# A change to a kernel

A Trainium2 kernel in raw Bass. Each change is traced through the code before it is run; then its result is given, and at the end why.

## The inputs

From the reference program:

~~~python
D_MODEL = 1024
BATCH = 1
SEQ = 512
DEPTH = 1
CTX_LEN = 256
GRID_W = 64
N_MIXERS = 3
ALPHA = (2 * DEPTH) ** 0.25
BETA = (8 * DEPTH) ** -0.25
LN_EPS = 1e-6
RMS_EPS = 1e-6
N_MOD = 6
FFN_HIDDEN = -(-8 * D_MODEL // (3 * 256)) * 256
POOL_WINDOWS = (2, 4, 8, 16)
N_POOL_GROUPS = len(POOL_WINDOWS)
POOL_GROUP_DIM = D_MODEL // N_POOL_GROUPS
HGRN_HEAD_DIM = 128
HGRN_HEADS = D_MODEL // HGRN_HEAD_DIM
HGRN_CHUNK = 64
NA_HEAD_DIM = 64
NA_HEADS = D_MODEL // NA_HEAD_DIM
NA_ROWS = 8
NA_COLS = 16
NA_QBLOCK = 16
NA_KBAND = 32
N_POOL_LAYERS = len(range(0, DEPTH, N_MIXERS))
N_HGRN_LAYERS = len(range(1, DEPTH, N_MIXERS))
N_NA_LAYERS = len(range(2, DEPTH, N_MIXERS))
DEPTH_2 = 2
N_MIXERS_2 = 2
N_MLA_LAYERS = (DEPTH_2 + 1) // N_MIXERS_2
N_HYENA_LAYERS = DEPTH_2 // N_MIXERS_2
MLA_HEADS = 8
QK_NOPE_DIM = 128
QK_ROPE_DIM = 64
V_HEAD_DIM = 128
Q_LORA_RANK = 384
KV_LORA_RANK = 256
MLA_IN_DIM = Q_LORA_RANK + KV_LORA_RANK + QK_ROPE_DIM
ROPE_THETA = 10000.0
def setup_inputs(seed=0):
    out = dict(first_inputs(seed))
    for name, value in second_inputs(seed + 1).items():
        if name != "x":
            out[name + "_2"] = value
    return out
def setup_inputs(seed=0):
    import zlib
    import numpy as np
    out = dict(_drawn_inputs(seed))
    spreads = {}
    factors = {'pool_scale': 8.0,
     'mla_g_q_2': 8.0,
     'mla_g_kv_2': 8.0,
     'hy_freq_2': 3.381,
     'ln2_g_2': 2.762,
     'hy_d_bias_2': 2.853,
     'ln2_b_2': 5.025}
    for name, (base, spread) in spreads.items():
        noise = np.random.default_rng([zlib.crc32(name.encode()), seed]).standard_normal(out[name].shape)
        drawn = base * np.exp(spread * noise) if base else spread * noise
        out[name] = __import__('jax').numpy.asarray(drawn.astype(out[name].dtype))
    for name, factor in factors.items():
        out[name] = (out[name] * factor).astype(out[name].dtype)
    return out
~~~

## The kernel

This version passes the check below. Parts that the changes do not touch are left out, as marked.

~~~python
import math
from contextlib import ExitStack, contextmanager
import numpy as np
import concourse.bass as bass
from concourse import mybir
F32 = mybir.dt.float32
F32R = mybir.dt.float32r
I32 = mybir.dt.int32
ACT = mybir.ActivationFunctionType
ALU = mybir.AluOpType
AX_X = mybir.AxisListType.X
P = 128
T = 512
D = 1024
KD = D // P
# ... lines 16 to 23 left out
HALF = T // 2
# ... lines 25 to 55 left out
class Val:
    def __init__(self, const, step=0):
        self.const, self.step = const, step
    def __add__(self, n):
        return Val(self.const + n, self.step)
    def __mul__(self, n):
        return Val(self.const * n, self.step * n)
    def half(self):
        assert self.step % 2 == 0
        return Val(self.const // 2, self.step // 2)
    def of(self, loop_index):
        return self.const if not self.step else loop_index * self.step + self.const
class Token:
    def __init__(self, count, val):
        self.count, self.val = count, val
    def before(self):
        assert self.val.step
        return Token(self.count, self.val + -self.val.step)
class Count:
    def __init__(self, handle):
        self.handle, self.val = handle, Val(0)
    def did(self, instruction, by=1):
        instruction.then_inc(self.handle, by)
        self.val = self.val + by
        return Token(self, self.val)
class Program:
# ... lines 82 to 90 left out
    def sb(self, ctx, name, shape, dt=F32):
        return ctx.enter_context(self.nc.sbuf_tensor(name, shape, dt))
    def wait(self, engine, *tokens):
        for t in tokens:
            if t is not None:
                engine.wait_ge(t.count.handle, t.val.of(self.index))
# ... lines 97 to 108 left out
def build_program(nc, a, out):
    ctx = ExitStack()
    with ctx:
        p = Program(nc, ctx)
        PE, SC, VE, GP, SP = nc.tensor, nc.scalar, nc.vector, nc.gpsimd, nc.sync
        pe, act, dve, pool, used = p.pe, p.act, p.dve, p.pool, p.used
        wait = p.wait
        X = p.sb(ctx, "x_residual", [P, KD, T])
        AH = p.sb(ctx, "act_hi", [P, KD, T], F32R)
        AL = p.sb(ctx, "act_lo", [P, KD, T], F32R)
# ... lines 119 to 124 left out
        AFF = p.sb(ctx, "affine", [P, 7, 2, KD])
        ident = p.sb(ctx, "identity", [P, P])
# ... lines 127 to 131 left out
        ps = ctx.enter_context(nc.psum_tensor("ps", [P, 8, 512], F32))
        def par(name, k=0):
            at, n = PARAMS[name]
            assert k < n
            return PV[:, at + k:at + k + 1]
# ... lines 137 to 139 left out
        def f32(ap):
            return ap.bitcast(F32)
# ... lines 142 to 145 left out
        def mm3(o, lh, ll, rh, rl, start, stop, **kw):
            PE.matmul(o, lh, rh, start=start, stop=False, **kw)
            PE.matmul(o, lh, rl, start=False, stop=False, **kw)
            return PE.matmul(o, ll, rh, start=False, stop=stop, **kw)
        stream = a["w_stream"]
        def fetch(c):
            if c.step == 0 and c.const >= N_CHUNKS:
                return
            slot = c.const % 2
            if c.const >= 2:
                wait(SP, Token(p.lo_done, c + -1))
            src = stream[c.const] if not c.step else stream[bass.ds(c.of(p.index), 1)].rearrange("a p n -> (a p) n")
            p.raw[slot].did(SP.dma_start(WR[:, slot, :], src), 16)
        def split(c):
            if c.step == 0 and c.const >= N_CHUNKS:
                return
            slot = c.const % 2
            landed = Token(p.raw[slot], c.half() * 16 + 16)
            if c.const >= 2:
                wait(SC, Token(used, c + -1))
            wait(SC, landed)
            p.hi_done.did(SC.activation(WH[:, slot, :], WR[:, slot, :], ACT.Copy))
            wait(GP, Token(p.hi_done, c + 1))
# ... lines 169 to 173 left out
        def take(c):
# ... lines 175 to 177 left out
            wait(PE, Token(p.lo_done, c + 1))
            slot = c.const % 2
# ... lines 180 to 205 left out
        with s1:
            MC = 3
            MW = p.sb(s1, "mod_ring", [P, 4, KD, MC * P])
# ... lines 209 to 229 left out
            s_spec = p.count("filter_io")
# ... lines 231 to 239 left out
            wait(VE, cleared, Token(mod_used, Val(4)))
            wait(SC, Token(mod_used, Val(4)))
# ... lines 242 to 276 left out
            wait(GP, th)
            tab_done = pool.did(GP.tensor_tensor(tabl[:, :, :], tabr, f32(tabh[:, :, :]), ALU.subtract))
            def modulate(first, ring):
                for slot in range(2):
                    transfer = first + slot
                    wait(SP, Token(mod_used, transfer + 1))
# ... lines 283 to 285 left out
                for k in range(KD):
                    for slot in range(2):
                        src, dst = MW[:, ring + slot, k, :], macc[:, slot, :]
                        if k == 0:
                            wait(VE, Token(s_mod[ring + slot], s_mod[ring + slot].val),
                                 Token(mod_summed, first + (slot + 1)))
                            ins = VE.tensor_scalar(dst, src, sc[:, 0:1], None, ALU.mult)
                        else:
                            wait(VE, t[slot])
# ... lines 295 to 300 left out
            def mod_sum(transfer, slot):
                wait(PE, Token(mod_used, transfer + 5))
# ... lines 303 to 310 left out
            wait(SP, fsd_done)
            for k in range(KD):
                got_x = s_x.did(SP.dma_start(X[:, k, :], a["xT"][k * P:(k + 1) * P, :]), 16)
            with p.loop(2, rises, extra=[s_spec, mod_used, mod_summed, *s_mod]) as order:
                stored = Token(s_spec, s_spec.val)
                butterfly = Token(dve, dve.val)
                got_before = Token(pe, pe.val)
                for n in range(2):
                    for kind in range(2):
                        unit = 2 * n + kind
                        for q in range(4):
                            if q == 3:
                                wait(PE, butterfly)
# ... lines 324 to 327 left out
                        wait(GP, got_before)
# ... lines 329 to 337 left out
                        for q in range(4):
                            engine, count = (GP, pool) if q % 2 == 0 else (VE, dve)
                            wait(engine, his[q])
# ... lines 341 to 356 left out
                        for f, banks in enumerate(((4, 5), (6, 3))):
# ... lines 358 to 362 left out
                            butterfly = dve.did(VE.tensor_tensor(kspec[:, f, 2 * kind + 1, :], ps[:, banks[0], :],
                                                                 odd[:, f, :], ALU.subtract))
                    wait(SC, butterfly)
                    for f in range(2):
                        dst = a["spectra"][bass.ds(order, 1), n, f].rearrange("a p c t -> (a p) c t")
                        stored = s_spec.did(SC.dma_start(dst, kspec[:, f, :, :]), 16)
            spectra_stored = s_spec.val
            wait(VE, Token(mod_summed, mod_summed.val))
# ... lines 371 to 388 left out
        def layer_norm(tag, arrived, mean_by_sum, eps, to_a, keep, next_chunk):
            st = ExitStack()
            with st:
                sq = p.sb(st, f"{tag}_squares", [P, 4, T])
                var = p.sb(st, f"{tag}_variance", [P, T])
                val = p.sb(st, f"{tag}_values", [P, KD, T])
# ... lines 395 to 397 left out
                if mean_by_sum:
                    wait(PE, arrived[-1], made_ones)
                    ins = PE.matmul(ps[:, 0, :], mean_w[:, :], x_sum[:, :], start=True, stop=True)
                else:
                    for k in range(KD):
                        wait(PE, arrived[k])
# ... lines 404 to 422 left out
                wait(GP, t)
# ... lines 424 to 431 left out
                ready, scaled = [], []
# ... lines 433 to 435 left out
                if to_a is None:
                    for k in range(KD):
                        wait(SC, scale(k, gain, val[:, k, :]))
# ... lines 439 to 453 left out
                for k in range(KD):
# ... lines 455 to 458 left out
                    else:
                        wait(SC, scale(k, keep[0], X[:, k, :]))
                        act.did(SC.activation(X[:, k, :], X[:, k, :], ACT.Identity, bias=keep[1][:, k:k + 1]))
                return ready
        def settle(*engines):
            for engine in engines:
                wait(engine, *(Token(c, c.val) for c in (pe, act, dve, pool)))
# ... lines 466 to 474 left out
        def split_act(dst_hi, dst_lo, src, ready, hi_by=None):
            wait(VE, ready)
            hi = dve.did(VE.tensor_copy(dst_hi, src))
            wait(VE, hi)
            return dve.did(VE.tensor_tensor(dst_lo, src, f32(dst_hi), ALU.subtract))
# ... lines 480 to 485 left out
        def ffn(tag, up, down, conv, a_ready, gate_col):
            st = ExitStack()
            with st:
# ... lines 489 to 532 left out
                def moved(tok, step_):
                    return Token(tok.count, Val(tok.val.const, step_[tok.count]))
# ... lines 535 to 545 left out
                def ended(tok):
                    return Token(tok.count, Val(tok.val.const + n * tok.val.step))
                finish_second(Val(KF - 1), 1, ended(a1[2]), ended(a1[3]))
                hidden_done = Token(dve, dve.val)
                base_d = FIRST_CHUNK[down]
                def down_chunk(c, k, first, last_):
                    wh, wl = take(c)
                    for m in range(KD):
                        ins = mm3(ps[:, m, :], wh[:, m, :], wl[:, m, :], tile(HH, k), tile(HL, k), first, last_)
                        if last_:
                            banks.append(pe.did(ins))
# ... lines 557 to 568 left out
                arrived = []
                for m in range(KD):
                    wait(VE, banks[m])
                    factor = gate_col[:, m:m + 1] if gate_col is not None else 1.0
                    arrived.append(dve.did(VE.scalar_tensor_tensor(out=X[:, m, :], in0=ps[:, m, :], scalar=factor,
                                                                   in1=X[:, m, :], op0=ALU.mult, op1=ALU.add)))
                return arrived
        def out_linear(layer, rh, rl, tiles):
            base = FIRST_CHUNK[layer]
            def one(c, m, s, first):
                wh, wl = take(c)
                out_bank = tile(ps, m)
                for k in range(KD):
                    if first:
                        wait(PE, tiles[k])
                    ins = mm3(out_bank, wh[:, k, :], wl[:, k, :], rh[:, k, :], rl[:, k, :], k == 0, k == KD - 1)
                done = used.did(ins)
                wait(VE, done)
                t = dve.did(VE.tensor_tensor(tile(X, m), tile(X, m), out_bank, ALU.add))
                wait(VE, t)
                if first:
                    return dve.did(VE.tensor_copy(x_sum[:, :], tile(X, m)))
                return dve.did(VE.tensor_tensor(x_sum[:, :], x_sum[:, :], tile(X, m), ALU.add))
            one(Val(base), Val(0), 0, True)
            one(Val(base + 1), Val(1), 1, False)
            with p.loop(KD // 2 - 1, per(2, dve=4)):
                for s in range(2):
                    t = one(Val(base + 2 + s, 2), Val(2 + s, 2), s, False)
            return [Token(dve, dve.val)]
        wait(SP, tab_done)
# ... lines 599 to 601 left out
        s2 = ExitStack()
        with s2:
# ... lines 604 to 609 left out
            for engine in (VE, SC, GP):
                wait(engine, Token(mod_summed, mod_summed.val))
            settle(VE, SC, GP)
# ... lines 613 to 615 left out
            wait(GP, got_x, got_decay, stage1_dve, clear)
# ... lines 617 to 619 left out
            def window_sum(engine, count, bufs, k, w, t):
                steps = w.bit_length() - 1
                src, lo, hi, width, at = hx[:, k, :], 1, 0, 2, steps % 2
                low_edge, high_edge = 1, L
                while True:
                    dst = bufs[at % 2]
                    wait(engine, t)
                    t = count.did(engine.tensor_tensor(dst[:, low_edge:high_edge],
                                                       src[:, low_edge - lo:high_edge - lo],
                                                       src[:, low_edge + hi:high_edge + hi], ALU.add))
                    if width == w:
                        return dst, t
                    src, lo, hi = dst, width // 2, width // 2
                    low_edge, high_edge = low_edge + lo, high_edge - hi
                    width, at = 2 * width, at + 1
            inputs = {}
            for k in (0, 1, 4, 2, 3, 5, 6, 7):
                t = dve.did(VE.tensor_scalar(hx[:, k, PAD:PAD + T], X[:, k, :], AFF[:, 0, 0, k:k + 1],
                                             MOD[:, k:k + 1], ALU.mult, ALU.add))
                inputs[k] = t
                wait(SC, t)
                scaled[k] = act.did(SC.activation(X[:, k, :], X[:, k, :], ACT.Copy, scale=ALPHA_1))
            def finish_pool(k, total, t, sub_engine, sub_count):
                w = POOL_WINDOWS[k // 2]
                wait(VE, t)
                inside = dve.did(VE.scalar_tensor_tensor(out=df[:, k, :], in0=total[:, PAD:PAD + T], scalar=1.0 / w,
                                                         in1=hx[:, k, PAD:PAD + T], op0=ALU.mult,
                                                         op1=ALU.subtract))
                sides = ((slice(0, PAD), slice(PAD, 2 * PAD)), (slice(T - PAD, T), slice(T, T + PAD)))
                for side, (cols, at) in enumerate(sides):
                    u = dve.did(VE.tensor_tensor(edge[:, 2 * (k // 4) + side, :], total[:, at],
                                                 icnt[:, k // 2, side * PAD:(side + 1) * PAD], ALU.mult))
                for side, (cols, at) in enumerate(sides):
                    wait(VE, u, inside)
                    t = dve.did(VE.tensor_tensor(df[:, k, cols], edge[:, 2 * (k // 4) + side, :], hx[:, k, at],
                                                 ALU.subtract))
                wait(SC, t)
                hi = act.did(SC.activation(AH[:, k, :], df[:, k, :], ACT.Copy))
                wait(sub_engine, hi)
                lows[k] = sub_count.did(sub_engine.tensor_tensor(AL[:, k, :], df[:, k, :], f32(AH[:, k, :]),
                                                                 ALU.subtract))
            narrow = {}
            for k in range(4):
                wait(GP, narrow[k - 1][1] if k else None)
                narrow[k] = window_sum(GP, pool, (scratch_n[:, 0, :], sums_n[:, k, :]), k, POOL_WINDOWS[k // 2],
                                       inputs[k])
            for k in range(4):
                wait(VE, Token(dve, dve.val))
                total, t = window_sum(VE, dve, (scratch_w[:, 0, :], scratch_w[:, 1, :]), 4 + k,
                                      POOL_WINDOWS[2 + k // 2], inputs[4 + k])
                finish_pool(k, *narrow[k], GP, pool)
                finish_pool(4 + k, total, t, VE, dve)
            arrived = []
            for cc in range(2):
                wh, wl = take(Val(cc))
                for g2 in range(2):
                    g = 2 * cc + g2
                    wait(PE, lows[2 * g], lows[2 * g + 1])
                    for m in range(2):
                        for k in range(2):
                            b = (g2 * 2 + m) * 2 + k
                            ins = mm3(ps[:, 2 * g + m, :], wh[:, b, :], wl[:, b, :], AH[:, 2 * g + k, :],
                                      AL[:, 2 * g + k, :], k == 0, k == 1)
                done = used.did(ins)
                wait(VE, done)
                for m in range(4 * cc, 4 * cc + 4):
                    wait(VE, scaled[m])
                    arrived.append(dve.did(VE.scalar_tensor_tensor(out=X[:, m, :], in0=ps[:, m, :],
                                                                   scalar=AFF[:, 0, 1, m:m + 1], in1=X[:, m, :],
                                                                   op0=ALU.mult, op1=ALU.add)))
        ready = layer_norm("n0", arrived, False, EPS_1, (AFF[:, 1, 0, :], AFF[:, 1, 1, :]),
                           (AFF[:, 2, 0, :], AFF[:, 2, 1, :]), FIRST_CHUNK["up_1"])
        for engine in (VE, SC):
            wait(engine, Token(s_spec, s_spec.val))
        arrived = ffn("f0", "up_1", "down_1", None, ready, G2)
        ready = layer_norm("n1", arrived, False, EPS_1, (par_all("ln_g1"), par_all("ln_b1")),
                           (ALPHA_2, AFF[:, 3, 1, :]), FIRST_CHUNK["mla_in"])
        s4 = ExitStack()
        with s4:
# ... lines 699 to 713 left out
            PTH = p.sb(s4, "probs_t_hi", [P, 4, T], F32R)
            PTL = p.sb(s4, "probs_t_lo", [P, 4, T], F32R)
            sm = p.sb(s4, "softmax_stats", [P, 4, 4])
            with ExitStack() as s4a:
                LAT = p.sb(s4a, "latents", [P, 6, T])
# ... lines 719 to 721 left out
            OH = p.sb(s4, "heads_hi", [P, HEADS, T], F32R)
            OL = p.sb(s4, "heads_lo", [P, HEADS, T], F32R)
            s_rope = p.count("rope")
            settle(SP, VE, SC)
            s_rope.did(SP.dma_start(swap[:, :], a["rope_swap"]), 16)
            s_rope.did(SP.dma_start(rc[:, :], a["rope_consts"]), 16)
            got_rope = s_rope.did(SP.dma_start(posi, a["positions"].broadcast_to([P, T])), 16)
# ... lines 729 to 739 left out
            from_quarter = dve.did(VE.tensor_scalar(turns, turns, -1.0, math.pi / 2, ALU.mult, ALU.add))
            def split_kept(dst_hi, dst_lo, src, ready_tok):
                wait(SC, ready_tok)
                hi = act.did(SC.activation(dst_hi, src, ACT.Copy))
                wait(VE, hi)
                return dve.did(VE.tensor_tensor(dst_lo, src, f32(dst_hi), ALU.subtract))
            base = FIRST_CHUNK["mla_in"]
            lat, squared, summed = [], [], []
            def sum_squares(m):
# ... lines 749 to 754 left out
                summed.append(pe.did(ins))
            def inverse_rms(g, rank):
                wait(VE, summed[-1])
                t = dve.did(VE.tensor_scalar(stat[:, 2 * g, :], ps[:, 6 + g, 0:4], 1.0 / rank, EPS_RMS,
                                             ALU.mult, ALU.add))
                wait(GP, t)
                return pool.did(GP.tensor_tensor(stat[:, 2 * g + 1, :], stat[:, 2 * g, :], minus_half[:, :], ALU.pow))
            def normalise(g, tiles, gains, inverse):
                wait(PE, inverse, lat[4 * g])
                for q in range(4):
                    ins = PE.matmul(ps[:, 4 * g, q * P:(q + 1) * P], stat[:, 2 * g + 1, q:q + 1].broadcast_to([P, P]),
                                    ident[:, :], start=True, stop=True, skip_group_check=True)
                wait(VE, pe.did(ins))
                toks = []
                for i, m in enumerate(tiles):
                    wait(VE, lat[m])
                    toks.append(dve.did(VE.scalar_tensor_tensor(out=LAT[:, m, :], in0=LAT[:, m, :],
                                                                scalar=par(gains, i), in1=ps[:, 4 * g, :],
                                                                op0=ALU.mult, op1=ALU.mult)))
                return toks
            first_two = take_two(Val(base), ready)
            for m in range(6):
                if m < 2:
                    done = first_two[m]
                else:
                    wh, wl = take(Val(base + m))
                    for k in range(KD):
                        ins = mm3(ps[:, m, :], wh[:, k, :], wl[:, k, :], AH[:, k, :], AL[:, k, :],
# ... lines 783 to 785 left out
                lat.append(act.did(SC.activation(LAT[:, m, :], ps[:, m, :], ACT.Copy)))
# ... lines 787 to 791 left out
                if m < KQ + KKV:
                    wait(SC, lat[m], summed[m - 2] if m >= 2 else None)
                    squared.append(act.did(SC.activation(sq2[:, m % 2, :], LAT[:, m, :], ACT.Square)))
# ... lines 795 to 805 left out
            inputs = [split_kept(AH[:, m, :], AL[:, m, :], LAT[:, m, :], scaled_q[m]) for m in range(KQ)]
            inverse_kv = inverse_rms(1, RKV)
            def swap_halves(bank, src, raw):
                wait(PE, raw, got_rope)
                return pe.did(PE.matmul(ps[:, bank, :], swap[:, :], src, start=True, stop=True))
            def rotate(bank, src, swapped, dst_hi, dst_lo):
                wait(VE, swapped, signed)
                t2 = dve.did(VE.tensor_tensor(W1[:, :], sinv[:, :], ps[:, bank, :], ALU.mult))
                wait(VE, cosine)
                t3 = dve.did(VE.tensor_tensor(src, src, cosv[:, :], ALU.mult))
                wait(VE, t2, t3)
                t4 = dve.did(VE.tensor_tensor(src, src, W1[:, :], ALU.add))
                return t2, split_act(dst_hi, dst_lo, src, t4)
            swapped = swap_halves(5, LAT[:, 5, :], lat[5])
            scaled_kv = normalise(1, range(KQ, KQ + KKV), "g_kv", inverse_kv)
            inputs += [split_kept(AH[:, m, :], AL[:, m, :], LAT[:, m, :], scaled_kv[m - KQ])
                       for m in range(KQ, KQ + KKV)]
            _, k_rope = rotate(5, LAT[:, 5, :], swapped, krh[:, :], krl[:, :])
            wait(PE, *inputs[:KQ])
            base = FIRST_CHUNK["mla_heads"]
            def head_group(g, base_c):
                before_act, before_dve = act.val, dve.val
                def keep(dst_hi, dst_lo, bank, done):
                    wait(SC, done)
                    hi = act.did(SC.activation(dst_hi, ps[:, bank, :], ACT.Copy))
                    wait(VE, hi)
                    return dve.did(VE.tensor_tensor(dst_lo, ps[:, bank, :], f32(dst_hi), ALU.subtract))
                q_kept, raw = [], []
                wait(PE, Token(act, before_act + -6))
                for ch in range(4):
# ... lines 836 to 839 left out
                    for i, m in enumerate(tiles_of):
                        for k in range(KQ):
                            b = i * KQ + k
                            ins = mm3(ps[:, m, :], wh[:, b, :], wl[:, b, :], AH[:, k, :], AL[:, k, :],
                                      k == 0, k == KQ - 1)
                    done = used.did(ins)
                    for m in tiles_of:
                        if ch < 2:
                            q_kept.append(keep(QH[:, m, :], QL[:, m, :], m, done))
                        else:
                            wait(SC, done, Token(dve, before_dve))
                            raw.append(act.did(SC.activation(W0[:, m - 4, :], ps[:, m, :], ACT.Copy)))
                wait(PE, Token(dve, before_dve))
# ... lines 853 to 856 left out
                for h in range(4):
                    for k in range(KKV):
                        ins = mm3(ps[:, h, :], wh[:, h * KKV + k, :], wl[:, h * KKV + k, :], AH[:, KQ + k, :],
                                  AL[:, KQ + k, :], k == 0, k == KKV - 1)
# ... lines 861 to 864 left out
                slot = (base_c + 5).const % 2
                take(base_c + 5)
                for q in range(4):
                    bank = 4 + q
                    wait(PE, (raw[0], raw[1], rope0[0], rope1[0])[q])
                    for k in range(KKV):
                        cols = slice(q * P, (q + 1) * P)
                        ins = mm3(ps[:, bank, :], AH[:, KQ + k, cols], AL[:, KQ + k, cols],
                                  WH[:, slot, k * T:(k + 1) * T], WL[:, slot, k * T:(k + 1) * T],
# ... lines 874 to 877 left out
                def score(h, q):
                    rows = slice((h % 2) * ROPE, (h % 2) * ROPE + ROPE)
                    cols = slice(q * P, (q + 1) * P)
                    wait(PE, exps.get((h - 1, q)))
                    mm3(ps[:, q, :], QH[:, h, cols], QL[:, h, cols], KH[:, h, :], KL[:, h, :], True, False)
                    scored = pe.did(mm3(ps[:, q, :], QH[rows, 4 + h // 2, cols], QL[rows, 4 + h // 2, cols],
# ... lines 884 to 894 left out
                    wait(VE, t)
                    probs[h, q] = dve.did(VE.tensor_scalar(PB[:, q, :], PB[:, q, :], sm[:, q, 3:4], None, ALU.mult))
                wait(PE, k_kept[-1], rope1[1])
                for q in range(4):
                    score(0, q)
                    if q:
                        divide(0, q - 1)
                divide(0, 3)
                kept, results = {}, None
                wait(PE, v_kept[-1])
                for h in range(4):
                    for q in range(4):
                        bank = 4 + q % 2
                        wait(PE, probs[h, q], kept.get(bank))
                        for kt in range(4):
                            ins = PE.transpose(ps[:, bank, kt * P:(kt + 1) * P], PB[:, q, kt * P:(kt + 1) * P],
                                               ident[:, :])
                        transposed[h, q] = pe.did(ins)
                        cols = slice(q * P, (q + 1) * P)
                        src = ps[:, bank, :].rearrange("p (k q) -> p k q", k=4)
                        wait(SC, transposed[h, q], results)
                        hi = act.did(SC.activation(PTH[:, :, cols], src, ACT.Copy))
                        wait(VE, hi)
                        kept[bank] = dve.did(VE.tensor_tensor(PTL[:, :, cols], src, f32(PTH[:, :, cols]),
                                                              ALU.subtract))
                        if h < 3:
                            if q:
                                divide(h + 1, q - 1)
                            score(h + 1, q)
                    if h < 3:
                        divide(h + 1, 3)
                    bank = 6 + h % 2
                    wait(PE, kept[4], kept[5], result_read.get(bank))
                    for kt in range(4):
                        ins = mm3(ps[:, bank, :], VH[:, kt, h * P:(h + 1) * P], VL[:, kt, h * P:(h + 1) * P],
                                  PTH[:, kt, :], PTL[:, kt, :], kt == 0, kt == 3)
                    results = pe.did(ins)
                    result_read[bank] = keep(tile(OH, g + h), tile(OL, g + h), bank, results)
            with p.loop(N_GROUPS, per(6, pe=2 + 4 * (4 + 4 + 1), act=4 + 2 + 4 + 4 + 4 * (4 + 4 + 1),
                                      dve=4 + 2 * 5 + 4 + 4 + 4 * (4 * 5 + 1))):
                head_group(Val(0, 4), Val(base, 6))
            heads_done = Token(dve, dve.val)
            arrived = out_linear("mla_out", OH, OL, [heads_done] * KD)
        ready = layer_norm("n2", arrived, True, EPS_2, (par_all("a_g0"), par_all("a_b0")),
                           (ALPHA_2, AFF[:, 4, 1, :]), FIRST_CHUNK["up_2"])
        arrived = ffn("f1", "up_2", "down_2", "conv0", ready, None)
        ready = layer_norm("n3", arrived, False, EPS_2, (par_all("f_g0"), par_all("f_b0")),
                           (ALPHA_2, AFF[:, 5, 1, :]), FIRST_CHUNK["hy_in"])
# ... lines 943 to 964 stand in the diff
                wh, wl = take(c)
                wait(PE, read)
                for k in range(KD):
                    ins = mm3(ps[:, bank, :], wh[:, k, :], wl[:, k, :], AH[:, k, :], AL[:, k, :],
# ... lines 969 to 1090 stand in the diff
        done = layer_norm("n5", arrived, False, EPS_2, None, (par_all("f_g1"), par_all("f_b1")), None)
        s_out = p.count("stored")
        for k in range(KD):
            wait(SP, done[k])
            stored = s_out.did(SP.dma_start(out[k * P:(k + 1) * P, :], X[:, k, :]), 16)
        wait(SP, stored)
        wait(SP, Token(s_xs, s_xs.val))
def time_order():
    return np.concatenate([np.arange(0, T, 2), np.arange(1, T, 2)])
def shape_constants():
    f32 = np.float32
    order = time_order()
    freq = (2 * np.arange(HALF) + 1) * np.pi / (2 * T)
    fwd = np.zeros((P, 16, P), f32)
    inv = np.zeros((P, 8, HALF), f32)
    for kind, fn in enumerate((np.cos, np.sin)):
        for parity in range(2):
            times = np.arange(parity, T, 2)
            table = fn(np.outer(times, freq))
            for k in range(2):
                for f in range(2):
                    fwd[:, ((kind * 2 + parity) * 2 + k) * 2 + f] = table[k * P:(k + 1) * P, f * P:(f + 1) * P]
            for f in range(2):
                inv[:, (kind * 2 + parity) * 2 + f] = table.T[f * P:(f + 1) * P] / T
    t = np.linspace(0.0, 1.0, T, dtype=f32)[:, None]
    bands = (HY_EMB - 1) // 2
    w = (2.0 * math.pi * np.arange(T, dtype=f32)[:, None] / T).astype(f32)
    fr = np.linspace(1e-4, bands - 1, bands, dtype=f32)[None, :]
    z = np.concatenate([t, np.cos(fr * w), -np.sin(fr * w)], axis=-1).astype(f32)
    deltas = np.abs(np.linspace(math.log(0.3) / 1e-2, math.log(1.5) / 1e-2, D, dtype=f32))
    decay = np.exp(-t * deltas).astype(f32)
    steps = np.arange(T)
    counts = []
    for win in POOL_WINDOWS:
        lo = win // 2
        start, end = np.clip(steps - lo, 0, T), np.clip(steps + win - lo, 0, T)
        counts.append(np.concatenate([1.0 / (end - start)[:PAD], 1.0 / (end - start)[T - PAD:]]))
    inv_freq = (1.0 / (10000.0 ** (np.arange(0, ROPE, 2, dtype=f32) / f32(ROPE)))).astype(f32)
    rope = np.stack([np.tile(inv_freq, 4), np.tile(np.repeat([-1.0, 1.0], ROPE // 2), 2)], 1).astype(f32)
    swap = np.zeros((P, P), f32)
    rows = np.arange(P)
    swap[rows, rows ^ (ROPE // 2)] = 1.0
    return {
        "dft_fwd": fwd, "dft_inv": inv, "hy_z": np.ascontiguousarray(z[order].T),
        "decay": np.ascontiguousarray(decay[order].reshape(4, P, D).transpose(1, 0, 2)),
        "inv_count": np.ascontiguousarray(np.broadcast_to(np.array(counts, f32), (P, 4, 2 * PAD))),
        "rope_consts": rope, "rope_swap": swap, "identity": np.eye(P, dtype=f32),
    }
# ... lines 1139 to 1143 left out
def weight_stream(i):
    parts = []
    pw = i["pool_w"][0].reshape(2, 2, 2, P, 2, P)
    parts.append(pw.transpose(0, 3, 1, 4, 2, 5).reshape(2, P, CHUNK))
    w = by_output_tile(i["ffn_w_in"][0])
    parts.append(w.reshape(2, KF, P, CHUNK).transpose(1, 0, 2, 3).reshape(2 * KF, P, CHUNK))
    parts.append(i["ffn_w_out"][0].reshape(KF, P, D))
    w = i["mla_w_in_2"][0]
    parts.append(by_output_tile(np.concatenate([w, w[:, RQ + RKV:]], axis=1)))
    uq = i["mla_w_uq_2"][0].reshape(KQ, P, HEADS, NOPE + ROPE)
    ukv = i["mla_w_ukv_2"][0].reshape(KKV, P, HEADS, NOPE + VD)
    for g in range(N_GROUPS):
        hs = slice(4 * g, 4 * g + 4)
        nope = uq[:, :, hs, :NOPE].reshape(KQ, P, 2, 2, P).transpose(2, 1, 3, 0, 4).reshape(2, P, 2 * KQ * P)
        rope = uq[:, :, hs, NOPE:].reshape(KQ, P, 2, P).transpose(2, 1, 0, 3).reshape(2, P, KQ * P)
        for part in (nope, rope):
            padded = np.zeros((2, P, CHUNK), part.dtype)
            padded[:, :, :part.shape[2]] = part
            parts.append(padded)
        parts.append(ukv[:, :, hs, :NOPE].transpose(1, 2, 0, 3).reshape(1, P, CHUNK))
        parts.append(ukv[:, :, hs, NOPE:].transpose(1, 0, 2, 3).reshape(1, P, CHUNK))
    parts.append(by_output_tile(i["mla_w_o_2"][0]))
    def conv_ffn(layer):
        w = by_output_tile(i["ffn_w_up_2"][layer])
        parts.append(w.reshape(2, KF, P, CHUNK).transpose(1, 0, 2, 3).reshape(2 * KF, P, CHUNK))
        parts.append(i["ffn_w_down_2"][layer].reshape(KF, P, D))
    conv_ffn(0)
    parts.append(by_output_tile(i["hy_w_in_2"][0]))
    parts.append(by_output_tile(i["hy_w_o_2"][0]))
# ... lines 1173 to 1178 left out
def lay_out(i):
    cols = {
# ... lines 1181 to 1185 left out
        "hy_d": columns(i["hy_d_bias_2"][0]), "conv0": taps(i["ffn_w_conv_2"][0]),
        "conv1": taps(i["ffn_w_conv_2"][1]),
    }
    for layer in range(2):
        for key, name in (("a", "ln1"), ("f", "ln2")):
            cols[f"{key}_g{layer}"] = columns(i[f"{name}_g_2"][layer])
            cols[f"{key}_b{layer}"] = columns(i[f"{name}_b_2"][layer])
    arrays = {
        "params": np.ascontiguousarray(np.concatenate([cols[n] for n in PARAMS], axis=1)),
# ... lines 1195 to 1206 left out
def kernel(**inputs):
# ... lines 1208 to 1211 left out
    aps = {n: nc.dram_tensor(f"in_{n}", v.shape, mybir.dt.from_np(v.dtype), kind="ExternalInput").ap()
           for n, v in arrays.items()}
    aps["spectra"] = nc.dram_tensor("spectra", (2, 2, 2, P, 4, T), F32, kind="Internal").ap()
    aps["x_spill"] = nc.dram_tensor("x_spill", (KD, P, T), F32, kind="Internal").ap()
    out = nc.dram_tensor("out_x", (D, T), F32, kind="ExternalOutput").ap()
# ... lines 1217 to 1219 left out
~~~

## The check

Each version is built for the chip and then run in the instruction-level simulator with its race detector on. The run must end, and the outputs must be finite and agree with the reference within bounds. A version can fail by a data race, a semaphore race, a deadlock, NaN or inf, wrong values, a read of memory that it has not written, or a refusal by the build. The simulator fills memory that was never written with NaN and refuses most reads of bytes that still belong to an earlier tile. The race detector takes semaphore waits and drains, with what follows from them, as order. Queue order serves between TensorE's matmuls and transposes, except in the row-tile case below; on another engine it does not order a compute instruction's write after an earlier compute instruction's read, whatever the distance. It also counts as data races, when nothing orders them, two engines on one PSUM bank and 32-partition quadrant, reads included; two matmuls from different row tiles of one tiling mode into one bank and quadrant; and two Pool instructions in which different Q7 cores both read or both write the same 16 partitions, the cores being counted from each operand's start partition. A wait on an engine's compute instruction covers its earlier compute instructions. Most reads of SBUF or PSUM bytes last written under another tensor's name are refused, padding included.

## Change 1, to the kernel above

~~~diff
--- before.py
+++ after.py
@@ -943,22 +943,21 @@
         s5 = ExitStack()
         with s5:
             U = p.sb(s5, "hy_branches", [P, 24, T])
-            YH = p.sb(s5, "hy_product_hi", [P, 2, 4, T], F32R)
-            YL = p.sb(s5, "hy_product_lo", [P, 2, 4, T], F32R)
             FH = p.sb(s5, "dft_fwd_hi", [P, 16, P], F32R)
             FL = p.sb(s5, "dft_fwd_lo", [P, 16, P], F32R)
             IH = p.sb(s5, "dft_inv_hi", [P, 8, HALF], F32R)
             IL = p.sb(s5, "dft_inv_lo", [P, 8, HALF], F32R)
             KS = p.sb(s5, "hy_filter", [P, 4, T])
             s_tab, s_xs, s_ks = p.count("tables"), p.count("x_spill"), p.count("filter_load")
-            spilled = []
-            SP_wait = ready
+            with ExitStack() as s5a:
+                raw_tabs = p.sb(s5a, "dft_raw", [P, 2, 4 * T])
+            YH = p.sb(s5, "hy_product_hi", [P, 2, 4, T], F32R)
+            YL = p.sb(s5, "hy_product_lo", [P, 2, 4, T], F32R)
             kept_all = Token(act, act.val)
-            wait(SP, kept_all)
-            for k in range(KD):
-                spilled = s_xs.did(SP.dma_start(a["x_spill"][k], X[:, k, :]), 16)
             base = FIRST_CHUNK["hy_in"]
             settle(VE, SC, SP)
+            for i, name in enumerate(("dft_fwd", "dft_inv")):
+                got_tabs = s_tab.did(SP.dma_start(raw_tabs[:, i, :], a[name].rearrange("p a b -> p (a b)")), 16)
             def short_conv(m, bank, done):
                 return conv3(tile(U, m), bank, [column("hy_short", m * 3 + s) for s in range(3)], done, None)
             def branch(c, m, bank, read):
@@ -969,122 +968,154 @@
                               k == 0, k == KD - 1)
                 return short_conv(m, bank, used.did(ins))
             b0, b1 = (short_conv(Val(u), u, done) for u, done in enumerate(take_two(Val(base), ready)))
+            wait(SP, kept_all)
+            for k in range(KD):
+                spilled = s_xs.did(SP.dma_start(a["x_spill"][k], X[:, k, :]), 16)
+            wait(VE, got_tabs)
+            flat = lambda t: t[:, :, :].rearrange("p a b -> p (a b)")
+            for i, (h_, l_) in enumerate(((FH, FL), (IH, IL))):
+                tabs_done = split_act(flat(h_), flat(l_), raw_tabs[:, i, :], None)
             with p.loop(11, per(2, act=2, dve=4)):
                 for u, b in ((0, b0), (1, b1)):
                     branch(Val(base + 2 + u, 2), Val(2 + u, 2), u, Token(dve, Val(b.val.const, 4)))
             branches = Token(dve, dve.val)
-            raw_t = X[:, 0:4, :].rearrange("p a b -> p (a b)")
-            raw_i = X[:, 4:8, :].rearrange("p a b -> p (a b)")
-            wait(SP, spilled)
-            s_tab.did(SP.dma_start(raw_t, a["dft_fwd"].rearrange("p a b -> p (a b)")), 16)
-            got_tabs = s_tab.did(SP.dma_start(raw_i, a["dft_inv"].rearrange("p a b -> p (a b)")), 16)
-            wait(VE, got_tabs)
-            flat = lambda t: t[:, :, :].rearrange("p a b -> p (a b)")
-            for raw_, h_, l_ in ((raw_t, FH, FL), (raw_i, IH, IL)):
-                tabs_done = split_act(flat(h_), flat(l_), raw_, None)
-            def conv_half(order, n, z_ready):
-                wait(PE, z_ready)
-                zsplit = []
+            left = {0: branches, 1: branches}
+            z_ready = {0: branches, 1: branches}
+            filter_read, multiplied, inverted, outs = [Token(s_spec, s_spec.val)], [], [], []
+            S = lambda i: X[:, i, :]
+            for engine in (SC, VE, GP):
+                wait(engine, spilled)
+            def product_slot(s):
+                slot = s % 3
+                return (YH[:, slot], YL[:, slot]) if slot < 2 else (AH[:, 0:4, :], AL[:, 0:4, :])
+            def transpose_z(half, bank_set, transformed):
+                n = half % 2
+                wait(PE, z_ready[n], left[bank_set], tabs_done)
                 for q in range(4):
+                    bank = 4 * bank_set + q
                     for m in range(4):
                         zt_ = U[:, 4 * n + m, :].rearrange("p (t two) -> p two t", two=2)
                         src = zt_[:, q // 2, (q % 2) * P:(q % 2 + 1) * P]
-                        ins = PE.transpose(ps[:, q, m * P:(m + 1) * P], src, ident[:, :])
+                        ins = PE.transpose(ps[:, bank, m * P:(m + 1) * P], src, ident[:, :])
                     t = pe.did(ins)
-                    wait(SC, t)
-                    hi = act.did(SC.activation(AH[:, 4 + q, :], ps[:, q, :], ACT.Copy))
+                    wait(SC, t, transformed)
+                    hi = act.did(SC.activation(AH[:, 4 + q, :], ps[:, bank, :], ACT.Copy))
                     wait(VE, hi)
-                    zsplit.append(dve.did(VE.tensor_tensor(AL[:, 4 + q, :], ps[:, q, :], f32(AH[:, 4 + q, :]),
-                                                           ALU.subtract)))
-                wait(PE, zsplit[-1])
-                mult_done = zsplit[-1]
-                for f in range(2):
-                    wait(SP, mult_done, tabs_done, Token(s_spec, Val(s_spec.val.const)))
-                    ks = s_ks.did(SP.dma_start(KS[:, :, :], a["spectra"][order, n, f]), 16)
-                    for kind in range(2):
-                        for parity in range(2):
-                            for k in range(2):
-                                b = ((kind * 2 + parity) * 2 + k) * 2 + f
-                                ins = mm3(ps[:, 4 * (1 - f) + 2 * kind + parity, :], FH[:, b, :], FL[:, b, :],
-                                          AH[:, 4 + 2 * parity + k, :], AL[:, 4 + 2 * parity + k, :], k == 0, k == 1)
-                    fwd = pe.did(ins)
-                    bk = 4 * (1 - f)
-                    S = lambda i: X[:, i, :]
-                    wait(SC, fwd, mult_done)
-                    act.did(SC.activation(S(4), ps[:, bk + 1, :], ACT.Copy))
-                    t = act.did(SC.activation(S(5), ps[:, bk + 3, :], ACT.Copy))
-                    wait(VE, t, mult_done)
-                    dve.did(VE.tensor_tensor(S(0), ps[:, bk, :], S(4), ALU.add))
-                    dve.did(VE.tensor_tensor(S(1), ps[:, bk + 2, :], S(5), ALU.add))
-                    dve.did(VE.tensor_tensor(S(2), ps[:, bk, :], S(4), ALU.subtract))
-                    zpm = dve.did(VE.tensor_tensor(S(3), ps[:, bk + 2, :], S(5), ALU.subtract))
-                    wait(GP, zpm, ks)
-                    pool.did(GP.tensor_tensor(S(6), S(2), KS[:, 1, :], ALU.mult))
-                    t = pool.did(GP.tensor_tensor(S(7), S(3), KS[:, 3, :], ALU.mult))
-                    wait(GP, t)
-                    t = pool.did(GP.tensor_tensor(S(6), S(6), S(7), ALU.subtract))
-                    pool.did(GP.tensor_tensor(S(2), S(2), KS[:, 3, :], ALU.mult))
-                    t = pool.did(GP.tensor_tensor(S(3), S(3), KS[:, 1, :], ALU.mult))
-                    wait(GP, t)
-                    vdone = pool.did(GP.tensor_tensor(S(2), S(2), S(3), ALU.add))
-                    wait(VE, zpm, ks)
-                    dve.did(VE.tensor_tensor(S(4), S(0), KS[:, 0, :], ALU.mult))
-                    t = dve.did(VE.tensor_tensor(S(5), S(1), KS[:, 2, :], ALU.mult))
-                    wait(VE, t)
-                    dve.did(VE.tensor_tensor(S(4), S(4), S(5), ALU.subtract))
-                    dve.did(VE.tensor_tensor(S(0), S(0), KS[:, 2, :], ALU.mult))
-                    t = dve.did(VE.tensor_tensor(S(1), S(1), KS[:, 0, :], ALU.mult))
-                    wait(VE, t)
-                    t = dve.did(VE.tensor_tensor(S(0), S(0), S(1), ALU.add))
-                    wait(VE, t, vdone)
-                    sums = []
-                    for i, (dst, x1, x2, op) in enumerate(((1, 4, 6, ALU.add), (3, 0, 2, ALU.add),
-                                                           (5, 4, 6, ALU.subtract), (7, 0, 2, ALU.subtract))):
-                        sums.append(dve.did(VE.tensor_tensor(S(dst), S(x1), S(x2), op)))
-                    for i, dst in enumerate((1, 3, 5, 7)):
-                        wait(SC, sums[i])
-                        hi = act.did(SC.activation(YH[:, f, i, :], S(dst), ACT.Copy))
-                        wait(VE, hi)
-                        mult_done = dve.did(VE.tensor_tensor(YL[:, f, i, :], S(dst), f32(YH[:, f, i, :]),
-                                                             ALU.subtract))
-                wait(PE, mult_done)
-                outs = []
+                    left[bank_set] = dve.did(VE.tensor_tensor(AL[:, 4 + q, :], ps[:, bank, :], f32(AH[:, 4 + q, :]),
+                                                              ALU.subtract))
+                return left[bank_set]
+            def forward(f, bank_set, z_split):
+                wait(PE, z_split, left[bank_set])
+                for kind in range(2):
+                    for parity in range(2):
+                        for k in range(2):
+                            b = ((kind * 2 + parity) * 2 + k) * 2 + f
+                            ins = mm3(ps[:, 4 * bank_set + 2 * kind + parity, :], FH[:, b, :], FL[:, b, :],
+                                      AH[:, 4 + 2 * parity + k, :], AL[:, 4 + 2 * parity + k, :], k == 0, k == 1)
+                return pe.did(ins)
+            def butterfly(half, f, bank_set, transformed):
+                wait(SP, *filter_read)
+                ks = s_ks.did(SP.dma_start(KS[:, :, :], a["spectra"][half // 2, half % 2, f]), 16)
+                scratch_free = multiplied[-1] if multiplied else None
+                bk = 4 * bank_set
+                wait(SC, transformed, scratch_free)
+                act.did(SC.activation(S(4), ps[:, bk + 1, :], ACT.Copy))
+                t = act.did(SC.activation(S(5), ps[:, bk + 3, :], ACT.Copy))
+                wait(VE, t, scratch_free)
+                dve.did(VE.tensor_tensor(S(2), ps[:, bk, :], S(4), ALU.subtract))
+                minus = dve.did(VE.tensor_tensor(S(3), ps[:, bk + 2, :], S(5), ALU.subtract))
+                dve.did(VE.tensor_tensor(S(0), ps[:, bk, :], S(4), ALU.add))
+                left[bank_set] = dve.did(VE.tensor_tensor(S(1), ps[:, bk + 2, :], S(5), ALU.add))
+                wait(GP, minus, ks)
+                pool.did(GP.tensor_tensor(S(6), S(2), KS[:, 1, :], ALU.mult))
+                t = pool.did(GP.tensor_tensor(S(7), S(3), KS[:, 3, :], ALU.mult))
+                wait(GP, t)
+                v_cos = pool.did(GP.tensor_tensor(S(6), S(6), S(7), ALU.subtract))
+                pool.did(GP.tensor_tensor(S(2), S(2), KS[:, 3, :], ALU.mult))
+                t = pool.did(GP.tensor_tensor(S(3), S(3), KS[:, 1, :], ALU.mult))
+                wait(GP, t)
+                v_sin = pool.did(GP.tensor_tensor(S(2), S(2), S(3), ALU.add))
+                return ks, v_cos, v_sin
+            def products(half, f, bank_set, ks, v_cos, v_sin):
+                wait(VE, left[bank_set], ks)
+                dve.did(VE.tensor_tensor(S(4), S(0), KS[:, 0, :], ALU.mult))
+                t = dve.did(VE.tensor_tensor(S(5), S(1), KS[:, 2, :], ALU.mult))
+                wait(VE, t)
+                dve.did(VE.tensor_tensor(S(4), S(4), S(5), ALU.subtract))
+                dve.did(VE.tensor_tensor(S(0), S(0), KS[:, 2, :], ALU.mult))
+                t = dve.did(VE.tensor_tensor(S(1), S(1), KS[:, 0, :], ALU.mult))
+                wait(VE, t)
+                t = dve.did(VE.tensor_tensor(S(0), S(0), S(1), ALU.add))
+                filter_read[:] = [t, v_sin]
+                s = 2 * half + f
+                high, low = product_slot(s)
+                sums = {}
+                for i, dst, x1, x2, op, v in ((0, 1, 4, 6, ALU.add, v_cos), (2, 5, 4, 6, ALU.subtract, v_cos),
+                                              (1, 3, 0, 2, ALU.add, v_sin), (3, 7, 0, 2, ALU.subtract, v_sin)):
+                    wait(VE, t, v)
+                    sums[i] = dst, dve.did(VE.tensor_tensor(S(dst), S(x1), S(x2), op))
+                    wait(SC, sums[i][1], inverted[(s - 3) // 2] if s >= 3 else None)
+                    sums[i] += (act.did(SC.activation(high[:, i, :], S(dst), ACT.Copy)),)
+                for i in (0, 2, 1, 3):
+                    dst, _, hi = sums[i]
+                    wait(VE, hi)
+                    t = dve.did(VE.tensor_tensor(low[:, i, :], S(dst), f32(high[:, i, :]), ALU.subtract))
+                multiplied.append(t)
+            def invert(half, bank_set):
+                order, n = divmod(half, 2)
+                slots = [product_slot(2 * half + f) for f in range(2)]
+                wait(PE, multiplied[2 * half + 1], left[bank_set])
+                backs = []
                 for m in range(4):
+                    bank = 4 * bank_set + m
+                    cols = slice(m * P, (m + 1) * P)
                     for parity in range(2):
-                        n_k = 0
-                        for f in range(2):
-                            for kind in range(2):
-                                b = (kind * 2 + parity) * 2 + f
-                                cols = slice(m * P, (m + 1) * P)
-                                ins = mm3(ps[:, m, parity * HALF:(parity + 1) * HALF],
-                                          YH[:, f, 2 * parity + kind, cols], YL[:, f, 2 * parity + kind, cols],
-                                          IH[:, b, :], IL[:, b, :], n_k == 0, n_k == 3)
-                                n_k += 1
-                    t = pe.did(ins)
-                    wait(VE, t)
+                        terms = [(f, kind) for f in range(2) for kind in range(2)]
+                        for f, kind in terms:
+                            b = (kind * 2 + parity) * 2 + f
+                            high, low = slots[f]
+                            ins = mm3(ps[:, bank, parity * HALF:(parity + 1) * HALF],
+                                      high[:, 2 * parity + kind, cols], low[:, 2 * parity + kind, cols],
+                                      IH[:, b, :], IL[:, b, :], (f, kind) == terms[0], (f, kind) == terms[-1])
+                    backs.append(pe.did(ins))
+                inverted.append(backs[-1])
+                gated = []
+                for m in range(4):
+                    wait(VE, backs[m])
                     view = lambda ap: ap.rearrange("p (t two) -> p two t", two=2)
                     z = U[:, 4 * n + m, :]
                     gate = U[:, 8 * (order + 1) + 4 * n + m, :]
-                    y = ps[:, m, :].rearrange("p (two t) -> p two t", two=2)
-                    t = dve.did(VE.scalar_tensor_tensor(out=view(z), in0=view(z),
-                                                        scalar=par("hy_d", 8 * order + 4 * n + m), in1=y,
-                                                        op0=ALU.mult, op1=ALU.add))
-                    wait(VE, t)
-                    t = dve.did(VE.tensor_tensor(z, z, gate, ALU.mult))
-                    if order == 1:
-                        t = split_act(AH[:, 4 * n + m, :], AL[:, 4 * n + m, :], z, t)
-                    outs.append(t)
-                wait(PE, outs[-1])
-                return outs
-            z0 = conv_half(0, 0, branches)
-            z1 = conv_half(0, 1, branches)
-            r0 = conv_half(1, 0, z0[-1])
-            r1 = conv_half(1, 1, z1[-1])
-            wait(SP, r1[-1])
+                    y = ps[:, 4 * bank_set + m, :].rearrange("p (two t) -> p two t", two=2)
+                    left[bank_set] = dve.did(VE.scalar_tensor_tensor(out=view(z), in0=view(z),
+                                                                     scalar=par("hy_d", 8 * order + 4 * n + m),
+                                                                     in1=y, op0=ALU.mult, op1=ALU.add))
+                    wait(VE, left[bank_set])
+                    gated.append(dve.did(VE.tensor_tensor(z, z, gate, ALU.mult)))
+                z_ready[n] = gated[-1]
+                if order == 1:
+                    wait(SC, backs[-1])
+                    for m in range(4):
+                        outs.append(split_kept(AH[:, 4 * n + m, :], AL[:, 4 * n + m, :], U[:, 4 * n + m, :],
+                                               gated[m]))
+            def to_frequency(half, transformed):
+                z_split = transpose_z(half, 1, transformed)
+                return forward(0, 1, z_split), forward(1, 0, z_split)
+            spectra = to_frequency(0, None)
+            for half in range(4):
+                multiply_first = butterfly(half, 0, 1, spectra[0])
+                products(half, 0, 1, *multiply_first)
+                if half:
+                    invert(half - 1, 1)
+                multiply_second = butterfly(half, 1, 0, spectra[1])
+                if half < 3:
+                    spectra = to_frequency(half + 1, spectra[1])
+                products(half, 1, 0, *multiply_second)
+            invert(3, 0)
+            wait(SP, multiplied[-1])
             for k in range(KD):
                 back = s_xs.did(SP.dma_start(X[:, k, :], a["x_spill"][k]), 16)
             wait(VE, back)
-            arrived = out_linear("hy_out", AH, AL, r0 + r1)
+            arrived = out_linear("hy_out", AH, AL, outs)
         ready = layer_norm("n4", arrived, True, EPS_2, (par_all("a_g1"), par_all("a_b1")),
                            (ALPHA_2, AFF[:, 6, 1, :]), FIRST_CHUNK["up_3"])
         arrived = ffn("f2", "up_3", "down_3", "conv1", ready, None)
~~~

### Trace

1. Hunk order.
   - Allocation: `raw_tabs` [P,2,4*T] is opened and closed in `s5a`, and `YH`/`YL` come after it. The spill loop moves down. Two `s_tab` DMAs now follow `settle(VE, SC, SP)`.
   - After `b0, b1`: SP waits `kept_all` and spills X; VE waits `got_tabs` and runs two `split_act` calls into FH/FL and IH/IL. The 11-trip loop then follows, its text unchanged.
   - The old post-loop table load into X and its split are removed.
   - `conv_half` becomes `transpose_z`, `forward`, `butterfly`, `products` and `invert`, with two PSUM bank sets (0-3, 4-7), three product slots (YH/YL 0, 1 and AH/AL 0:4), and scratch S(0..7) in X.
   - The tail reloads X after `multiplied[-1]`, and `out_linear` takes `outs`.

2. Space and aliasing. `raw_tabs` is 2*2048*4 = 16384 bytes per partition. YH is 2*4*512*4 = 16384 bytes, so YH plausibly takes the same bytes and the peak does not grow. Does a YH write overtake a `raw_tabs` read? The first YH write is SC in `products(0,0,..)`. It follows VE sums, which follow `transformed`, which PE reaches only after `wait(PE, z_ready[n], left[bank_set], tabs_done)`. `tabs_done` is VE's last split. Every `high`/`low` row read later is first written under YH/YL. Closed.

3. Table DMA against older tenants. `settle` makes SP wait for the current pe, act, dve and pool values, which cover the engines' work in the earlier scopes. FH, FL, IH and IL are written by VE, which is settled as well.

4. Spill. `kept_all = Token(act, act.val)` is taken after layer_norm's `act.did(SC.activation(X[:, k, :]...` writes. SP waits it before the DMA, and SC, VE and GP each wait `spilled` before touching S(i). Closed.

5. Count arithmetic around the loop. The loop waits on `Token(dve, Val(b.val.const, 4))`, which resolves to b.const + 4*i. Call dve before the two unrolled convs d. `per(2, act=2, dve=4)` covers two convs, so each conv gives dve +2 and act +1. Thus b0 = d+2 and b1 = d+4.

   Before the change the loop began at d+4. Trip 0, u=0 ended at d+6, and trip 1's wait on bank 0 was b0+4 = d+6, exact.

   After the change two `split_act` calls stand between b1 and the loop. Each contains `hi = dve.did(VE.tensor_copy(...))` and `return dve.did(VE.tensor_tensor(...))`, +2 each, +4 in total. The loop begins at d+8.

6. Loop by hand, bank 0 (bank 1 is the same plus 2).
   - Trip 0: wait d+2; the unrolled conv on bank 0 ended at d+2. Good.
   - Trip 1: wait d+6. Trip 0's conv on bank 0 ends at d+10. Value d+6 is only the first table split, so the wait passes with trip 0's bank-0 reads outstanding.
   - Trip 5: wait d+22. Trip 4's conv ends at d+8+16+2 = d+26. Value d+22 is trip 3's.
   - Trip 10: wait d+42, needed d+46.

   Every trip from 1 on waits for the conv two uses back instead of the last one. The lag is exactly the four new increments.

7. Does another wait close the gap? `take(c)` has `wait(PE, Token(p.lo_done, c + 1))`. The low part waits `hi_done`, an SC instruction; its split waits `wait(SC, Token(used, c + -1))`, which is a PE count. `used` says the matmuls of an earlier chunk ended, not that VE read them. The weight path runs SP, SC, GP, PE. SC's own queue may place the weight split of chunk c after the conv activation of chunk c-2, so an SC read of the bank could be covered that way. VE is not in the printed part of this chain.

   `conv3` itself is left out. Its counts (one act, two dve) and the dve token used to free the bank indicate VE instructions that finish with the bank. Nothing printed makes SC, GP or SP wait for those VE instructions inside the loop.

8. Consequence on trip 1: PE issues `mm3(ps[:, 0, :], ...)` for chunk base+4 while VE may still read ps bank 0 for chunk base+2. The PSUM page of the Trainium skill says that a TensorE write and a VectorE read in one bank and quadrant at the same time is a collision, and that the chip does not arbitrate it. The checker counts the unordered pair whether or not the cycles overlap. The same holds for bank 1 in the second half of each trip.

9. Remaining places: product slots. s=3 waits inverted[0] (slot 0 held s=0, half 0); s=4 waits inverted[0] (slot 1, s=1); s=5 waits inverted[1] (slot 2, s=2, half 1); s=6 waits inverted[1]; s=7 waits inverted[2]. `invert(half-1)` is built before `products(half,1)`, so each list entry exists. Closed.

10. PSUM sets after the loop. `left[1]` is updated by `transpose_z`, `butterfly` and `invert`, and `left[0]` by the second `butterfly` and by `invert(3, 0)`. `forward(1, 0, ..)` waits `left[0]`. Both start at `branches`, the final dve value, so the loop's last reads are covered.

11. Scratch and KS. `butterfly` waits `multiplied[-1]` on SC and VE; GP enters through `minus`, behind that wait. KS is refilled only after `filter_read = [t, v_sin]`. AH 4:8 is rewritten after `transformed`, the previous forward's token. `outs` for half 2 writes AH 0:4 after `backs[-1]` of half 2, the last reader of slot 2. Each closes on its named wait.

12. Weighing. Space, aliasing and the new pipeline hold in the printed lines. The stale loop wait does not: from trip 1 the PE write to bank u is ordered only behind the conv two uses back, and the wait that used to free the bank is short by 4. It comes before any of the Hyena pipeline. Values may still come out right if VE keeps ahead, so the unordered PSUM access is the first expected failure. The one reservation is the unseen body of `conv3`. The forecast is a data race on PSUM banks 0 and 1 in the 11-trip branch loop.

Verdict before the run: it fails with a data race (chance of passing: 8 in 100).

### Result

The version failed with a data race.

~~~text
PsumBankConflict: PSUM bank conflict (core 0): PE WRITE(ps) and the earlier DVE READ(ps) both use PSUM bank 0, partitions 0-31, and nothing orders them: the earlier instruction is DVE instruction #943 and engine PE is only synchronized with DVE instructions through #939.
Prior Instruction I-6026 : DVE TensorScalarPtr out=[dt.float32@hy_branches_set:R[DVE_tmp_6024][[12288, 128], [1, 511]]] in=[dt.float32@ps_set+1:[[4096, 128], [1, 511]], dt.float32@params_set:R[DVE_tmp_6031][[517, 128], [1, 1]], dt.float32@hy_branches_set:R[DVE_tmp_6024][[12288, 128], [1, 511]]] op0=AluOpType.mult reverse0=False op1=AluOpType.add reverse1=False apply_transpose=False is_tensor_scalar_addr=False is_scalar_tensor_tensor=True is_tensor_tensor_scan=False negate_second_output=False  update:S[s_dve]++1
Current Instruction I-5949 :  PE Matmult wait:S[s_dve]>=R[PE_tmp_5946] out=[dt.float32@ps_set:[[4096, 128], [1, 512]]] in=[dt.float32r@act_hi_set:[[4096, 128], [1, 512]], dt.float32r@w_hi_set:[[2048, 128], [1, 128]]] start_tensor_calc=True stop_tensor_calc=False tile_size=(128, 128) tile_position=(0, 0) 
~~~

## Trying a fix

Step 6 found it: PE Matmult I-5949 waits through DVE #939, whereas bank 0's DVE read is #943, four increments later. The loop tokens must gain those four. Separately, `out_linear` lost `wait(PE, outs[-1])`: `tiles[0]` precedes bank 0's read in `invert(3, 0)`; `left[0]` covers it.

~~~diff
--- before.py
+++ after.py
@@ -978,5 +978,5 @@
             with p.loop(11, per(2, act=2, dve=4)):
                 for u, b in ((0, b0), (1, b1)):
-                    branch(Val(base + 2 + u, 2), Val(2 + u, 2), u, Token(dve, Val(b.val.const, 4)))
+                    branch(Val(base + 2 + u, 2), Val(2 + u, 2), u, Token(dve, Val(b.val.const + 4, 4)))
             branches = Token(dve, dve.val)
             left = {0: branches, 1: branches}
@@ -1116,4 +1116,5 @@
                 back = s_xs.did(SP.dma_start(X[:, k, :], a["x_spill"][k]), 16)
             wait(VE, back)
+            wait(PE, left[0])
             arrived = out_linear("hy_out", AH, AL, outs)
         ready = layer_norm("n4", arrived, True, EPS_2, (par_all("a_g1"), par_all("a_b1")),
~~~

With d the dve count before the unrolled convs, trip 1 now waits for d+10 and d+12, exactly where trip 0's convs end; trip 0 waits only for earlier table splits, so no cycle arises. `left[0]` orders the output matmuls after the last reads of banks 0-3. Neither edit adds an increment or space. The risk is a further fault in the new pipeline that the first race hid. Chance of passing: 85 in 100.

The patched version passed the check.

The pass confirms the loop hunk: exact from trip 1 on, so the patch cures the fault; it was not run on a chip. Trip 0 waits for more than it needs: its bank-0 matmuls now wait for the first table split (d+6), and its bank-1 matmuls for both (d+8). No run tested the `left[0]` hunk alone, so its need rests on the code. It orders more than bank 0's read: the first four `k` products can no longer overlap the reads of banks 1-3.

## Why change 1 failed

A token captured before a loop and extrapolated by `per`'s step is exact only if the loop starts at the count that the capture assumed; whatever its counter gains in between beyond that must be added to it. The two increments of b1's conv were already assumed by `b0`; the four of the splits were not. The rule and arithmetic are in the code; the bank rule is the check's and that of the Trainium skill's PSUM page. Before the change the splits stood after the loop, which therefore began at b1's value. A chip is exposed too: the wait really is short, and a TensorE write meeting a VectorE read in one bank and quadrant is a hardware error there. Whether they overlap in time is not run.

The trace in hindsight. The forecast was right. Steps 5 and 6 decided it; their counts hold on recount (d+6 against d+10, d+22 against d+26, d+42 against d+46). One sentence of step 6 is false for trip 1: "Every trip from 1 on waits for the conv two uses back". Trip 1's value d+6 is the end of the first table split, as the step itself says above; the sentence is exact from trip 2 on. Step 2 is false in "Every `high`/`low` row read later is first written under YH/YL": `product_slot` puts slot 2 in `AH` and `AL`, rows 0 to 3. Neither touches the forecast. Step 7 rested partly on the left-out body of `conv3`; the message settles that doubt by showing its DVE read of ps.

Step 12 is false in "the new pipeline hold in the printed lines". After `invert(3, 0)`, VE reads banks 0-3 for half 3, but in the failing version `out_linear` starts bank 0 behind `tiles[0]`, a half-2 token. The change dropped the old `wait(PE, outs[-1])`, and no printed wait put VE's bank-0 read before that first write (banks 1-3 are covered by `tiles[4]` to `tiles[7]`). A second PSUM race, on bank 0, is therefore likely; no run showed it: the failing run reported the loop's race, and the patched version already had `wait(PE, left[0])`. The trace named no second fault.

To carry over. When instructions are moved between a token's capture and a loop that extrapolates it by a fixed step, recount the loop's start value against the token. When a pipeline drops a closing wait, check which banks the next stage writes first and which tokens it waits for.
